# A change to a kernel

A Trainium2 kernel in Tile for eight cores. Each change is traced through the code before it is run; then its result is given, and at the end why.

## The inputs

From the reference program:

~~~python
D_MODEL = 1024
BATCH = 1
SEQ = 1024
DEPTH = 1
GRID_W = 64
N_HEADS = 8
HEAD_DIM = 64
ATTN_W = N_HEADS * HEAD_DIM
NA_WIN_H = 8
NA_WIN_W = 16
SSM_W = 512
SSM_GROUP = 16
SSM_GROUPS = SSM_W // SSM_GROUP
SSM_STATE = 64
N_DIR = 2
DT_MIN = 1e-3
DT_MAX = 1e-1
LAMBDA_RE_MAX = -1e-4
N_BRANCH = 2
IN_COLS = 3 * ATTN_W + SSM_W + N_BRANCH * D_MODEL
D_FF = 2816
PLE_DIM = 256
RMS_EPS = 1e-6
kernel_name = "hybrid_natten_s5_macaron_block"
~~~

The reference program's inputs, by name, type and shape, before any split over the cores:

~~~text
x: bfloat16 [1, 1024, 1024]
p: bfloat16 [1, 1, 1024, 256]
ffn1_norm: bfloat16 [1, 1024]
ffn1_w_gate: bfloat16 [1, 1024, 2816]
ffn1_w_up: bfloat16 [1, 1024, 2816]
ffn1_w_down: bfloat16 [1, 2816, 1024]
mix_norm: bfloat16 [1, 1024]
w_in: bfloat16 [1, 1024, 4096]
na_rpb: bfloat16 [1, 8, 15, 31]
ssm_lam_re: bfloat16 [1, 2, 32, 64]
ssm_lam_im: bfloat16 [1, 2, 32, 64]
ssm_log_dt: bfloat16 [1, 2, 32]
ssm_b_re: bfloat16 [1, 2, 32, 64, 16]
ssm_b_im: bfloat16 [1, 2, 32, 64, 16]
ssm_c_re: bfloat16 [1, 2, 32, 16, 64]
ssm_c_im: bfloat16 [1, 2, 32, 16, 64]
ssm_d: bfloat16 [1, 512]
ssm_glu_w: bfloat16 [1, 512, 512]
ssm_glu_b: bfloat16 [1, 512]
w_attn_out: bfloat16 [1, 512, 1024]
w_ssm_out: bfloat16 [1, 512, 1024]
w_out: bfloat16 [1, 1024, 1024]
ffn2_norm: bfloat16 [1, 1024]
ffn2_w_gate: bfloat16 [1, 1024, 2816]
ffn2_w_up: bfloat16 [1, 1024, 2816]
ffn2_w_down: bfloat16 [1, 2816, 1024]
ple_norm: bfloat16 [1, 1024]
ple_w_gate: bfloat16 [1, 1024, 1024]
ple_w_proj: bfloat16 [1, 256, 1024]
final_norm: bfloat16 [1024]
~~~

## The kernel

This version passes the check below. Parts that the changes do not touch are left out, as marked.

~~~python
import math
import ml_dtypes
import numpy as np
from concourse import bass, mybir
from concourse.libnrt import (
    PhysicalAddress,
    get_dma_mask_from_physical,
    logical_to_physical_core_id,
)
BF = mybir.dt.bfloat16
FH = mybir.dt.float16
F32 = mybir.dt.float32
# ... lines 13 to 18 left out
GROUPS = [list(range(8))]
NODE = 128
D = 1024
FT = 11
EPS = 1e-6
# ... lines 24 to 56 left out
def fl(t):
    return t.rearrange("p a b -> p (a b)")
class K:
    def __init__(self, tc, ins, outs):
        self.tc, self.nc, self.ins, self.out = tc, tc.nc, ins, outs[0]
    def pair_send(self, dst, src):
        tc = self.tc
        with tc.collective(replica_groups=GROUPS, shared_outs=[dst], sems=1,
                           alternate_barrier_sems=True) as cc:
            for arm in tc.SwitchCoreId([ET.Pool], n=NODE):
                ps = arm.pa.phys
                peer = PhysicalAddress.from_phys(ps ^ 1)
                cc.remote_dma(
                    dst, src, remote_sem=cc.sems[0], pid=peer.pnc, routing_id=peer.rid,
# ... lines 71 to 114 stand in the diff
        lo, hi = self.PARTS[i]
        if i == 0:
            self.ss = self.small.tile([128, 3], F32, name=f"ss_{name}")
            self.ms = self.small.tile([128, 3], F32, name=f"ms_{name}")
            self.junk = self.work.tile([128, D], BF, name="junk", tag="junk")
        ss, ms = self.ss, self.ms
        nc.scalar.activation(self.junk[:, lo:hi], h[:, lo:hi], AF.Square, accum_out=ss[:, i:i + 1],
                             scale=1.0 / 32)
        if i == 0:
            nc.gpsimd.tensor_scalar(ms[:, 0:1], ss[:, 0:1], EPS, None, ALU.add)
        else:
            nc.gpsimd.tensor_tensor(ms[:, i:i + 1], ss[:, i:i + 1], ms[:, i - 1:i], ALU.add)
    def rstd(self, ms, name):
# ... lines 128 to 150 stand in the diff
            self.nc.tensor.matmul(ps[:], lhsT=self.ident, rhs=self.cons[:], start=True, stop=True)
    CHUNKS = ((0, 2), (2, 4), (4, 6), (6, 8), (8, 11))
    def load_gu(self, f, chunks, gate=None):
        nc = self.nc
        g = self.ins[f + "_w_gate"][0].rearrange("(k p) c -> p k c", p=128)
        u = self.ins[f + "_w_up"][0].rearrange("(k p) c -> p k c", p=128)
        gu = {}
        for a, b in chunks:
            n, off = (b - a) * 128, 4096 * a
            for j, src in ((0, g), (1, u)):
                t = self.arA.tile([128, 8, n], BF, name=f"{f}_{j}_{a}", offset=off + 16 * n * j)
                if gate is not None:
                    gate(t[:, 0, 0:1])
                nc.sync.dma_start(out=t[:], in_=src[:, :, a * 128:b * 128])
# ... lines 165 to 176 left out
    def ffn(self, gu, wd, xT, recv, own=None, hooks={}, tail=None):
# ... lines 178 to 200 left out
        for f, ps in early:
# ... lines 202 to 204 left out
        for f in range(len(early), FT):
            ps = new(f)
# ... lines 207 to 210 left out
        send = self.work.tile([128, D], BF, name="send", tag="send")
# ... lines 212 to 214 left out
        for n in range(2):
            ns = slice(n * 512, n * 512 + 512)
# ... lines 217 to 223 left out
    def pieces(self, name, emit=None):
        tiles = []
        for i, (lo, hi) in enumerate(self.PARTS):
            t = (self.ps_b, self.ps_b, self.ps_a)[i].tile([128, hi - lo], F32, name=f"{name}{i}", tag="bba"[i])
            tiles.append(t)
            if emit:
                emit(t[:], lo, hi)
        return tiles
    def finish_ffn(self, ps, recv, res, name, after_recv=None):
        nc = self.nc
        xr = self.work.tile([128, D], F32, name="xr", tag="xr")
        nc.vector.scalar_tensor_tensor(xr[:], recv[:], 0.5, res, ALU.mult, ALU.add)
        if after_recv:
            after_recv(xr[:, 0:1])
        h = self.keep.tile([128, D], F32, name=name, tag="h", bufs=2)
        for i, (lo, hi) in enumerate(self.PARTS):
            nc.vector.scalar_tensor_tensor(h[:, lo:hi], ps[i][:], 0.5, xr[:, lo:hi], ALU.mult, ALU.add)
            self.rms_piece(h, i, name)
        return h, self.rstd(self.ms[:, 2:3], name)
# ... lines 243 to 255 stand in the diff
        dn = sp.tile([4, 16], BF, name="dn")
        G.dma_start(out=dn[:], in_=ins["ssm_d"][0].rearrange("(g i) -> g i", i=16))
        self.ssm_raw = (lamraw, ldt, craw, bnat, dn)
    def tmp(self, shape=(128, 8), dt=F32):
        self.n_tmp += 1
        return self.ssm.tile(list(shape), dt, name=f"sp{self.n_tmp}")
    def reduce_angle(self, a, shape, out=None):
        V, T = self.nc.vector, self.tmp
        u = T(shape) if out is None else out[0]
        V.tensor_scalar(u[:], a[:], 1.0 / TWO_PI, MAGIC, ALU.mult, ALU.add)
        V.tensor_scalar(u[:], u[:], MAGIC, None, ALU.subtract)
        r = T(shape) if out is None else out[1]
        src = a
        for c in (C1, C2, C3):
            V.scalar_tensor_tensor(r[:], u[:], -c, src[:], ALU.mult, ALU.add)
            src = r
        V.tensor_scalar(r[:], r[:], 3.1415925, -3.1415925, ALU.min, ALU.max)
        return r
    def ssm_prepare(self):
        nc, keep, sp, T = self.nc, self.keep, self.ssm, self.tmp
        V, G, idb = nc.vector, nc.gpsimd, self.ident
        self.n_tmp = 0
        lamraw, ldt, craw, bnat, dn = self.ssm_raw
# ... lines 279 to 290 left out
        G.tensor_copy(Y1b[:], Y1[:])
# ... lines 292 to 294 left out
        nc.scalar.activation(dt[:], ldt[:], AF.Exp)
# ... lines 296 to 300 left out
        nc.scalar.activation(mag[:], ld[:], AF.Exp)
        nc.scalar.activation(mag8[:], ld[:], AF.Exp, scale=8.0)
        r1 = self.reduce_angle(ang, (128, 8))
        th8 = T()
        V.tensor_scalar(th8[:], r1[:], 8.0, None, ALU.mult)
# ... lines 306 to 311 stand in the diff
        swap = sp.tile([128, 2, 64], BF, name="swapm")
        V.tensor_copy(swap[:, 0, :], idb[:, 64:128])
        V.tensor_copy(swap[:, 1, :], idb[:, 0:64])
        P = T((128, 2, 9, 8))
        V.memset(P[:, 0, 0, :], 1.0)
# ... lines 317 to 319 left out
        V.tensor_scalar(cos[:], sh2[:], -2.0, 1.0, ALU.mult, ALU.add)
        V.tensor_tensor(P[:, 0, 1, :], cos[:], mag[:], ALU.mult)
        V.tensor_tensor(P[:, 1, 1, :], sin[:], mag[:], ALU.mult)
        def cmul(dst_re, dst_im, ar, ai, br, bi, shape):
# ... lines 324 to 328 left out
            V.tensor_tensor(dst_re, t1[:], t2[:], ALU.subtract)
            V.tensor_tensor(dst_im, t3[:], t4[:], ALU.add)
        for m in (1, 2, 4):
            sl, lo = slice(m + 1, 2 * m + 1), slice(1, m + 1)
            bc = lambda q: P[:, q, m, :].unsqueeze(1).to_broadcast([128, m, 8])
            cmul(P[:, 0, sl, :], P[:, 1, sl, :], P[:, 0, lo, :], P[:, 1, lo, :], bc(0), bc(1),
                 (128, m, 8))
        A8 = keep.tile([128, 8, 128], F32, name="A8", tag="A8")
        nc.scalar.copy(A8[:], mag8[:].unsqueeze(2).to_broadcast([128, 8, 128]))
        V.memset(A8[:, :, 0:1], 0.0)
# ... lines 339 to 344 stand in the diff
        cT, dcol = sp.tile([128, 128], BF, name="cT"), sp.tile([128, 4], F32, name="dcol")
        V.tensor_copy(cT[:], tcx[:, 0, :])
        V.tensor_copy(dcol[:], tcx[:, 1, 0:4])
        l2, l2b, inv = T(), T(), T()
        V.tensor_tensor(l2[:], lre[:], lre[:], ALU.mult)
        V.tensor_tensor(l2b[:], lim, lim, ALU.mult)
        V.tensor_tensor(l2[:], l2[:], l2b[:], ALU.add)
        V.reciprocal(inv[:], l2[:])
        pm1, limn, cr, ci = T(), T(), T(), T()
        V.tensor_scalar(pm1[:], P[:, 0, 1, :], -1.0, None, ALU.add)
        V.tensor_scalar(limn[:], lim, -1.0, None, ALU.mult)
        cmul(cr[:], ci[:], pm1[:], P[:, 1, 1, :], lre[:], limn[:], (128, 8))
# ... lines 357 to 363 stand in the diff
        X2 = sp.tile([128, 8, 16], F32, name="X2")
        Y2 = sp.tile([128, 8, 16], F32, name="Y2")
        V.tensor_scalar(fl(X1[:]), cT[:], self.sgn_pm[:], None, ALU.mult)
        V.tensor_scalar(fl(X2[:]), sw[:, 0, :], -1.0, None, ALU.mult)
        V.tensor_scalar(fl(Y2[:]), sw[:, 1, :], self.sgn_mp[:], None, ALU.mult)
        b16 = lambda t: t.unsqueeze(2).to_broadcast([128, 8, 16])
# ... lines 370 to 375 left out
        BB1 = lin(Y1, cr, Y2, ci, ALU.add)
        yield
        BB2 = lin(Y2, cr, Y1, ci, ALU.subtract)
# ... lines 379 to 385 left out
        VB = sp.tile([128, 8, 8, 16], BF, name="VB")
# ... lines 387 to 417 left out
        yield
# ... lines 419 to 423 left out
        CM1 = keep.tile([128, 8, 8, 16], BF, name="CM1")
        CM2 = keep.tile([128, 8, 8, 16], BF, name="CM2")
        for CM, CL in ((CM1, CL1), (CM2, CL2)):
            G.tensor_copy(CM[:, 0:4], CL[:, 0:4, 1:9, :])
            G.tensor_copy(CM[:, 4:8], CL[:, 4:8, 1:9, :][:, :, ::-1])
        yield
        CSb = keep.tile([128, 2, 8, 128], BF, name="CSb")
        nc.scalar.activation(CSb[:, 1], pr[:], AF.Sin)
        nc.scalar.activation(rn[:], pr[:], AF.Sin, scale=0.5)
# ... lines 433 to 438 stand in the diff
            for s in range(8):
                nc.tensor.matmul(tz[:, g, s * 16:128], lhsT=Z[:, g, 112 - 16 * s:240 - 16 * s],
                                 rhs=CL1[:, g, 0:8 - s, :], start=s == 0, stop=False)
# ... lines 442 to 452 stand in the diff
            V.scalar_tensor_tensor(TZ[:, g, :], idb, dcol[:, g:g + 1], tz[:, g, :], ALU.mult, ALU.add)
        nc.scalar.copy(VM[:], tv[:])
        V.tensor_copy(VMS[:, :, 0:64], tv[:, :, 64:128])
        V.tensor_scalar(VMS[:, :, 64:128], tv[:, :, 0:64], -1.0, None, ALU.mult)
        yield
    def run(self):
        tc, nc, ins = self.tc, self.nc, self.ins
        from contextlib import ExitStack
        with ExitStack() as st:
            pool = lambda name, bufs=1, **kw: st.enter_context(tc.tile_pool(name=name, bufs=bufs, **kw))
            self.keep = keep = pool("keep")
            self.small = small = pool("small")
            self.work = work = pool("work")
            self.arW = arW = pool("arW")
            self.arA, self.arB = arA, arB = pool("arA"), pool("arB")
            PS = bass.MemoryType.PSUM
            self.ps_a = ps_a = pool("psa", 2, space=PS)
            self.ps_b = ps_b = pool("psb", 2, space=PS)
            self.ps_t = ps_t = pool("pst", 2, space=PS)
            st.enter_context(tc.manual_schedule(engines={ET.PE, ET.DVE, ET.Activation, ET.SP}))
            ssm_pool = tc.tile_pool(name="ssm", bufs=1)
            self.ssm = ssm_pool.__enter__()
# ... lines 475 to 481 stand in the diff
            nc.sync.dma_start(out=xo[:, 1, :], in_=ins["x"][0][bass.ds(128 - own_, 128), :])
            gu1 = self.load_gu("ffn1", self.CHUNKS[:1])
            g1raw = work.tile([8, 128], BF, name="g1raw")
            A.dma_start(out=g1raw[:], in_=ins["ffn1_norm"][0].rearrange("(k p) -> k p", p=128))
            self.ssm_load(A, G)
            gu1 |= self.load_gu("ffn1", self.CHUNKS[1:])
            wd1 = self.load_down("ffn1")
            win = ins["w_in"][0].rearrange("(k p) c -> p k c", p=128)
            wq = arW.tile([128, 8, 4, 64], BF, name="wq", offset=32768)
            for j, base in enumerate((0, 512, 1536, 1024)):
                nc.sync.dma_start(out=wq[:, :, j, :], in_=win[:, :, bass.ds(pid * 64 + base, 64)])
            wgt = [arW.tile([128, 8, 512], BF, name=f"wgt{n}", offset=8192 * n) for n in range(4)]
            def load_gates(ns):
                for n in ns:
                    nc.sync.dma_start(out=wgt[n][:], in_=win[:, :, 2048 + n * 512:2048 + (n + 1) * 512])
            load_gates((0, 1))
            self.ident = idb = cons[:, 0:128]
            self.identh = idh = keep.tile([128, 128], FH, name="identh")
            V.tensor_copy(idh[:], idb)
            self.mhalf = small.tile([128, 1], F32, name="mhalf")
            V.memset(self.mhalf[:], -0.5)
            self.sgn_pm = small.tile([128, 1], F32, name="sgn_pm")
            self.sgn_mp = small.tile([128, 1], F32, name="sgn_mp")
# ... lines 505 to 517 stand in the diff
            rx = []
            for s in range(2):
                A.activation(junk[:, 0:512], xo[:, s, 0:512], AF.Square, accum_out=sx[:, s:s + 1], scale=1.0 / 32)
                V.tensor_tensor_reduce(junk2[:, 0:512], xo[:, s, 512:1024], xo[:, s, 512:1024], 1.0 / D, EPS,
# ... lines 522 to 538 stand in the diff
            def other_gains():
                tgo = ps_t.tile([128, 28], BF, name="tgo", tag="tp")
                P_.transpose(tgo[:], graw[:], idb[0:28, 0:28])
                V.tensor_copy(gains[:], tgo[:])
                V.tensor_scalar(hglub[:], gains[:, 24:28], 0.5, None, ALU.mult)
            next(prep)
            next(prep)
            TE = keep.tile([128, 16, 64], BF, name="TE", tag="TE")
            BT = keep.tile([128, 9, 64], BF, name="BT")
            def bias_table():
                tr = ps_t.tile([31, 16], BF, name="trpb", tag="tp")
                P_.transpose(tr[:, 0:15], rpb[:], idb[0:15, 0:15])
                rpbT = work.tile([31, 15], BF, name="rpbT", tag="rpbT")
                V.tensor_copy(rpbT[:], tr[:, 0:15])
                return rpbT
            def bias_table2(rpbT):
                tb = ps_b.tile([128, 64, 16], F32, name="tbias", tag="b")
                for kc in range(64):
                    P_.matmul(tb[:, kc, 0:15], lhsT=cons[0:31, 192 + 63 - kc:192 + 191 - kc],
                              rhs=rpbT[:], start=True, stop=True)
                for hp, d0 in ((slice(0, 64), 0), (slice(64, 128), 1)):
                    mk = cons[hp, 128:192].unsqueeze(1).to_broadcast([64, 15, 64])
                    V.tensor_tensor(TE[hp, d0:d0 + 15, :], tb[hp, :, 0:15].rearrange("p k d -> p d k"),
                                    mk, ALU.add)
                G.memset(BT[0:64, 8, :], -1e30)
                G.memset(BT[64:128, 0, :], -1e30)
                G.tensor_copy(BT[0:64, 0:8, :], TE[0:64, 3:11, :])
# ... lines 566 to 583 stand in the diff
            uall = [arB.tile([128, 8, 4, 128], FH, name=f"uall{i}", offset=8192 * i) for i in range(2)]
            with tc.collective(replica_groups=GROUPS, shared_outs=[u[:] for u in uall], sems=2,
                               alternate_barrier_sems=True) as cc:
                ns_ = [cc.remote_dma_broadcast_einops(
                    uall[i][:].rearrange("p r k t -> p r (k t)"), fl(uT[:, 4 * i:4 * i + 4]),
                    remote_sem=cc.sems[i], repeat="R p f -> S p R f") for i in range(2)]
# ... lines 590 to 604 stand in the diff
            sP = arB.tile([64, 8, 128], BF, name="sP", offset=20480)
            U = keep.tile([128, 4, 128], BF, name="U")
            def gate_u(ap):
                G.tensor_copy(ap, uall[1][:, 0, 0, 0:1])
            def load_k(name, kt, cols, tag, gate):
                t = late.tile([128, kt, cols], BF, name=name, tag=tag)
                gate(t[:, 0, 0:1])
                nc.sync.dma_start(out=t[:], in_=ins[name][0].rearrange("(k p) c -> p k c", p=128))
                return t
            wglu = load_k("ssm_glu_w", 4, 512, "wglu", gate_u)
            wao = load_k("w_attn_out", 4, D, "wao", gate_u)
            pj = [ps_b.tile([128, 2, 512], F32, name=f"pj{j}", tag="b") for j in range(2)]
            def project(j, half):
                for n in range(2):
                    for k in range(4 * half, 4 * half + 4):
                        P_.matmul(pj[j][:, n, :], lhsT=wq[:, k, 2 * j:2 * j + 2, :],
                                  rhs=uall[half][:, 4 * n:4 * n + 4, k % 4, :],
                                  start=k == 0, stop=k == 7)
# ... lines 623 to 639 stand in the diff
            va = keep.tile([128, 8, 64], FH, name="va")
            geo, live = {}, {}
            for b in range(8):
                rs = min(max(2 * b - 4, 0), 8)
                geo[b] = (2 <= b <= 5, rs, 7 + rs - 2 * b)
            def scores(b):
                inner, rs, dr0 = geo[b]
                nk = 576 if inner else 512
                bias = fl(BT[:]) if inner else fl(TE[:])[:, dr0 * 64:dr0 * 64 + 512]
                S = ps_b.tile([128, D], F32, name="S", tag="b")
                for lo, hi in ((0, 512), (512, nk)):
                    if lo < hi:
                        P_.matmul(S[:, lo:hi], lhsT=qT[0:64, b * 128:(b + 1) * 128],
                                  rhs=kT[:, rs * 64 + lo:rs * 64 + hi], start=True, stop=False)
                        P_.matmul(S[:, lo:hi], lhsT=idb, rhs=bias[:, lo:hi], start=False, stop=True)
                mx = small.tile([128, 1], F32, name="mx", bufs=3)
# ... lines 656 to 660 left out
            def flip_p(b):
                inner = geo[b][0]
                P, sm = live[b]
                tp = ps_t.tile([128, 5, 128], FH, name="tpP", tag="tp")
# ... lines 665 to 674 left out
            def values(b):
                inner, rs, _ = geo[b]
# ... lines 677 to 681 left out
                if inner:
                    P_.matmul(O[:], lhsT=PT[0:64, 4, :], rhs=va[0:64, rs // 2 + 4, :],
                              start=False, stop=True)
                V.tensor_scalar(att[:, b, :], O[:], rc[:], None, ALU.mult)
            def transpose_v():
                tv = ps_t.tile([128, 8, 64], FH, name="tpv2", tag="tp")
                for j in range(8):
                    P_.transpose(tv[:, j, :], vT[64:128, j * 128:(j + 1) * 128], idh[64:128, 64:128])
                V.tensor_copy(va[:], tv[:])
            Ur = keep.tile([128, 4, 128], BF, name="Ur")
            vin = [arW.tile([128, 8, 128], F32, name="vin0", offset=25408),
                   work.tile([128, 8, 128], F32, name="vin1", tag="xr")]
            XX = [arW.tile([128, 8, 129], BF, name=f"XX{i}", offset=21248 + 2080 * i) for i in range(2)]
            zz = work.tile([128, 8, 128], F32, name="zz", tag="hT")
# ... lines 696 to 710 stand in the diff
            def unrotate(h):
                hs = slice(4 * h, 4 * h + 4)
                for q, eng in ((0, V), (1, G)):
                    o = XX[q][:, 0:4, 1:129] if h == 0 else XX[q][:, 4:8, 0:128][:, :, ::-1]
                    eng.tensor_tensor(o, zz[:, hs], CS[:, q, hs], ALU.mult)
            def ssm_out():
                Y = ps_a.tile([128, 4, 8, 16], F32, name="Y", tag="a")
                for g in range(4):
                    yo = fl(Y[:, g])
                    P_.matmul(yo, lhsT=U[:, g, :], rhs=TZ[:, g, :], start=True, stop=False)
                    for X, CM in ((XX[0], CM1), (XX[1], CM2)):
                        P_.matmul(yo, lhsT=X[:, g, 0:128], rhs=CM[:, g], start=False, stop=False)
# ... lines 723 to 729 stand in the diff
            G.tensor_copy(Ur[:], U[:, :, ::-1])
            def gate_s(ap):
                G.tensor_copy(ap, Ur[:, 0, 0:1])
            wso = load_k("w_ssm_out", 4, D, "wso", gate_s)
            wout = load_k("w_out", 8, D, "wout", gate_s)
            gu2 = self.load_gu("ffn2", self.CHUNKS[:2])
# ... lines 736 to 753 stand in the diff
                values(b)
            attr = arB.tile([128, 8, 64], BF, name="attr", offset=20480)
            yr = arB.tile([128, 8, 64], BF, name="yr", offset=21504)
            with tc.collective(replica_groups=GROUPS, shared_outs=[yr[:], attr[:]], sems=2,
                               alternate_barrier_sems=True) as cc:
                ny = cc.remote_dma_broadcast_einops(yr[:], gy[:], remote_sem=cc.sems[0],
                                                    rearrange="R (S c) t e -> S (c t) R e")
                na = cc.remote_dma_broadcast_einops(attr[:], att[:], remote_sem=cc.sems[1],
                                                    rearrange="R P S F -> S P R F")
                cc.wait_inc(cc.sems[0], ny, acquire=[yr[:]])
                cc.wait_inc(cc.sems[1], na, acquire=[attr[:]])
            four = work.tile([128, 4, 4, 128], BF, name="four", tag="hT")
            aT, yT, hy, y2 = (four[:, i] for i in range(4))
            gates(1)
            tY = ps_t.tile([128, 4, 128], BF, name="tY", tag="tp")
            for k in range(4):
                P_.transpose(tY[:, k, :], fl(yr[:])[:, k * 128:(k + 1) * 128], idb)
            V.tensor_copy(yT, tY[:])
            A.mul(hy, tY[:], 0.5)
            tA = ps_t.tile([128, 4, 128], BF, name="tA", tag="tp")
            for k in range(4):
                P_.transpose(tA[:, k, :], fl(attr[:])[:, k * 128:(k + 1) * 128], idb)
            V.tensor_copy(aT, tA[:])
            def gate_dma(ap):
                G.tensor_copy(ap, aT[:, 0, 0:1])
            gu2 |= self.load_gu("ffn2", self.CHUNKS[2:], gate_dma)
            zt = work.tile([128, 4, 128], F32, name="zt", tag="junk")
            glp = ps_a.tile([128, 4, 128], F32, name="gl", tag="a")
            for c in range(4):
                for k in range(4):
                    P_.matmul(glp[:, c, :], lhsT=wglu[:, k, c * 128:(c + 1) * 128], rhs=yT[:, k, :],
# ... lines 785 to 790 stand in the diff
            for src_, w, pp in ((aT, wao, (pa[:, 0:4], pa[:, 4:8])), (y2, wso, pb)):
                for c in range(8):
                    for k in range(4):
                        P_.matmul(pp[c // 4][:, c % 4, :], lhsT=w[:, k, c * 128:(c + 1) * 128], rhs=src_[:, k, :],
                                  start=k == 0, stop=k == 3)
            ma = work.tile([128, 8, 128], BF, name="ma", tag="hs")
            mb = work.tile([128, 8, 128], BF, name="mb", tag="send")
            mT = work.tile([128, 8, 128], BF, name="mT", tag="uT")
            hv = [slice(0, 4), slice(4, 8)]
            for h in hv:
                V.scalar_tensor_tensor(ma[:, h], tg[:, h], 1.0, pa[:, h], ALU.add, ALU.mult)
            for i, h in enumerate(hv):
                V.scalar_tensor_tensor(mb[:, h], tg[:, 8 + 4 * i:12 + 4 * i], 1.0, pb[i][:],
                                       ALU.add, ALU.mult)
                V.tensor_tensor(mT[:, h], ma[:, h], mb[:, h], ALU.add)
            po = self.pieces("po")
            h2 = keep.tile([128, D], F32, name="h2", tag="h", bufs=2)
            for ks in (range(0, 4), range(4, 8)):
                for (lo, hi), o in zip(self.PARTS, po):
                    for k in ks:
                        P_.matmul(o[:], lhsT=mT[:, k, :], rhs=wout[:, k, lo:hi], start=k == 0, stop=k == 7)
            self.warm(6)
            for i, (lo, hi) in enumerate(self.PARTS):
                V.scalar_tensor_tensor(h2[:, lo:hi], po[i][:], 0.5, h1[:, lo:hi], ALU.mult, ALU.add)
                self.rms_piece(h2, i, "f2")
# ... lines 816 to 822 stand in the diff
            wpg = arW.tile([128, 8, D], BF, name="wpg", offset=0)
            wgv = ins["ple_w_gate"][0].rearrange("(k p) c -> p k c", p=128)
            for n in range(2):
                nc.sync.dma_start(out=wpg[:, :, n * 512:(n + 1) * 512], in_=wgv[:, :, n * 512:(n + 1) * 512])
            wpp = late.tile([128, 4, D], BF, name="wpp", tag="wao")
            nc.sync.dma_start(out=wpp[:, 0:2, :], in_=ins["ple_w_proj"][0].rearrange("(k p) c -> p k c", p=128))
            fng = keep.tile([128, D], BF, name="fng", tag="TE")
            nc.sync.dma_start(out=fng[:], in_=ins["final_norm"][:].partition_broadcast(128))
            recv2 = keep.tile([128, D], BF, name="recv2", tag="recv")
            pT = work.tile([128, 2, 128], BF, name="pT")
            ppS = keep.tile([128, D], F32, name="ppS", tag="A8")
            def token_p():
                tpp = ps_t.tile([128, 2, 128], BF, name="tpp", tag="tp")
                for k in range(2):
                    P_.transpose(tpp[:, k, :], pt[:, k * 128:(k + 1) * 128], idb)
                A.copy(pT[:], tpp[:])
            def project_p():
                for n in range(2):
                    ns = slice(n * 512, n * 512 + 512)
                    pp = ps_t.tile([128, 512], F32, name="pproj", tag="tp")
                    for k in range(2):
                        P_.matmul(pp[:], lhsT=pT[:, k, :], rhs=wpp[:, k, ns], start=k == 0, stop=k == 1)
                    A.mul(ppS[:, ns], pp[:], 0.5)
            ps = self.ffn(gu2, wd2, x2T, recv2, own=x2o, hooks={8: token_p}, tail=project_p)
# ... lines 847 to 856 stand in the diff
            quarters = [slice(256 * i, 256 * i + 256) for i in range(4)]
            pg = [(ps_a, ps_b)[i % 2].tile([128, 256], F32, name=f"pgate{i}", tag="ab"[i % 2]) for i in range(4)]
            for i, ns in enumerate(quarters):
                for k in range(8):
                    P_.matmul(pg[i][:], lhsT=uP[:, k, :], rhs=wpg[:, k, ns], start=k == 0, stop=k == 7)
# ... lines 862 to 878 stand in the diff
~~~

## The check

Each version is built for the chip and then run in the instruction-level simulator with its race detector on. The run must end, and the outputs must be finite and agree with the reference within bounds. A version can fail by a data race, a semaphore race, a deadlock, NaN or inf, wrong values, a read of memory that it has not written, or a refusal by the build. The simulator fills memory that was never written with NaN and refuses most reads of bytes that still belong to an earlier tile. Tile gives a tile its slot at its first write; tiles of one tag take their slots in the order in which the code first writes them, while other ready work may be reordered; a deadlock over slots is found when the kernel is built.

## Change 1, to the kernel above

~~~diff
--- before.py
+++ after.py
@@ -71,44 +71,42 @@
                     dma_engine_mask=get_dma_mask_from_physical(ps, ps ^ 1),
                 )
             cc.wait_inc(cc.sems[0], 16, acquire=[dst])
-    def gather_out(self, hg, ms, pid):
+    def gather_out(self, hg, ss, ms, pid):
         tc, nc = self.tc, self.nc
-        got = self.arA.tile([128, 8, D], BF, name="got", offset=0)
-        gms = self.small.tile([128, 8], F32, name="gms")
-        hv = [slice(0, 512), slice(512, 1024)]
+        got = self.arA.tile([128, 8, D + 2], BF, name="got", offset=0)
+        cols = (slice(0, 512), slice(512, 768), slice(768, D + 2))
         parts = ((0, 2), (2, 4), (4, 6), (6, 8))
-        with tc.collective(replica_groups=GROUPS, shared_outs=[got[:], gms[:]], sems=6,
+        with tc.collective(replica_groups=GROUPS, shared_outs=[got[:]], sems=6,
                            alternate_barrier_sems=True) as cc:
             for arm in tc.SwitchCoreId([ET.Pool], n=NODE):
                 r = arm.logical % 8
                 phys = [logical_to_physical_core_id(arm.logical - r + i) for i in range(8)]
                 mask = [get_dma_mask_from_physical(p, phys[0]) for p in phys]
                 root = PhysicalAddress.from_phys(phys[0])
-                def put(dst, src, sem):
-                    cc.remote_dma(dst, src, remote_sem=cc.sems[sem], pid=root.pnc, routing_id=root.rid,
-                                  dma_engine_mask=mask[r])
-                put(got[:, r, hv[0]], hg[:, hv[0]], 0)
-                put(got[:, r, hv[1]], hg[:, hv[1]], 2 + r // 2)
-                put(gms[:, r:r + 1], ms, 1)
+                def put(i, sem):
+                    cc.remote_dma(got[:, r, cols[i]], hg[:, cols[i]], remote_sem=cc.sems[sem], pid=root.pnc,
+                                  routing_id=root.rid, dma_engine_mask=mask[r])
+                put(0, 0)
+                put(1, 1)
+                nc.gpsimd.tensor_tensor(ms[:, 3:4], ss[:, 3:4], ms[:, 2:3], ALU.add)
+                nc.gpsimd.tensor_tensor(hg[:, D:D + 2].bitcast(F32), ms[:, 3:4], self.mhalf[:], ALU.pow)
+                put(2, 2 + r // 2)
                 if r == 0:
                     bits = [m.bit_count() for m in mask]
-                    cc.wait_inc(cc.sems[0], sum(bits), acquire=[got[:, :, hv[0]]])
-                    cc.wait_inc(cc.sems[1], sum(bits), acquire=[gms[:]])
+                    for i in range(2):
+                        cc.wait_inc(cc.sems[i], sum(bits), acquire=[got[:, :, cols[i]]])
                     for i, (a, b) in enumerate(parts):
-                        cc.wait_inc(cc.sems[2 + i], sum(bits[a:b]), acquire=[got[:, a:b, hv[1]]])
+                        cc.wait_inc(cc.sems[2 + i], sum(bits[a:b]), acquire=[got[:, a:b, cols[2]]])
         o = self.out[0].rearrange("(r p) f -> p r f", r=8)
         with tc.If(pid == 0):
-            rs = self.small.tile([128, 8], F32, name="rs")
-            nc.gpsimd.tensor_tensor(rs[:], gms[:], self.mhalf[:].to_broadcast([128, 8]), ALU.pow)
-            fin = [self.arA.tile([128, b - a, D], BF, name=f"fin{a}", offset=16384 + 2048 * a)
-                   for a, b in parts]
-            for i, (a, b) in enumerate(parts):
-                for q in range(a, b):
-                    if q in (1, 5, 7):
-                        nc.scalar.mul(fin[i][:, q - a, :], got[:, q, :], rs[:, q:q + 1])
-                    else:
-                        nc.vector.tensor_scalar(fin[i][:, q - a, :], got[:, q, :], rs[:, q:q + 1], None, ALU.mult)
-                nc.sync.dma_start(out=o[:, a:b], in_=fin[i][:])
+            for q in range(8):
+                fin = self.arA.tile([128, D], BF, name=f"fin{q}", offset=16896 + 2048 * q)
+                rs = got[:, q, D:D + 2].bitcast(F32)
+                if q in (1, 4, 6):
+                    nc.scalar.mul(fin[:], got[:, q, 0:D], rs)
+                else:
+                    nc.vector.tensor_scalar(fin[:], got[:, q, 0:D], rs, None, ALU.mult)
+                nc.sync.dma_start(out=o[:, q], in_=fin[:])
     PARTS = ((0, 512), (512, 768), (768, 1024))
     def rms_piece(self, h, i, name):
         nc = self.nc
@@ -128,23 +126,31 @@
         r = self.small.tile([128, 1], F32, name=f"rstd_{name}")
         self.nc.gpsimd.tensor_tensor(r[:], ms, self.mhalf[:], ALU.pow)
         return r
-    def norm_T(self, h, gain, dst3, name, r, split=True):
+    def scaled(self, h, r, tag="hs", split=True):
         nc = self.nc
-        hs = self.work.tile([128, D], FH, name="hs", tag="hs")
+        hs = self.work.tile([128, D], FH, name="hs", tag=tag)
         nc.vector.tensor_scalar(hs[:, 0:512], h[:, 0:512], r[:], None, ALU.mult)
         if split:
             nc.scalar.mul(hs[:, 512:1024], h[:, 512:1024], r[:])
         else:
             nc.vector.tensor_scalar(hs[:, 512:1024], h[:, 512:1024], r[:], None, ALU.mult)
-        cut = 5
+        return hs
+    def flip(self, hs):
         tp = [self.ps_t.tile([128, 8, 128], FH, name=f"tp{i}", tag="tp") for i in range(2)]
         for k in range(8):
-            nc.tensor.transpose(tp[k >= cut][:, k, :], hs[:, k * 128:(k + 1) * 128], self.identh[:])
-        for a, b in ((0, 2), (2, cut)):
+            self.nc.tensor.transpose(tp[k >= 5][:, k, :], hs[:, k * 128:(k + 1) * 128], self.identh[:])
+        return tp
+    def gained(self, tp, gain, dst3):
+        nc = self.nc
+        for a, b in ((0, 2), (2, 5)):
             nc.vector.tensor_tensor(dst3[:, a:b, :], tp[0][:, a:b, :],
                                     gain[:, a:b].unsqueeze(2).to_broadcast([128, b - a, 128]), ALU.mult)
-        for k in range(cut, 8):
+        for k in range(5, 8):
             nc.scalar.activation(dst3[:, k, :], tp[1][:, k, :], AF.Copy, scale=gain[:, k:k + 1])
+    def norm_T(self, h, gain, dst3, r):
+        self.gained(self.flip(self.scaled(h, r)), gain, dst3)
+    def table(self, func):
+        self.nc.scalar.activation(self.idle[:], self.mhalf[:], func)
     def warm(self, n):
         ps = self.ps_a.tile([128, 512], F32, name="warm", tag="a")
         for _ in range(n):
@@ -243,13 +249,13 @@
     def ssm_load(self, A, G):
         ins, sp = self.ins, self.ssm
         lamraw = sp.tile([8, 2, 64], BF, name="lamraw")
-        bnat = self.work.tile([8, 2, 1024], BF, name="bnat", tag="xr")
-        for j, n in ((0, "ssm_b_re"), (1, "ssm_b_im")):
-            G.dma_start(out=bnat[:, j, :], in_=ins[n][0].rearrange("d g p i -> (d g) (p i)"))
         for j, n in ((0, "ssm_lam_re"), (1, "ssm_lam_im")):
             A.dma_start(out=lamraw[:, j, :], in_=ins[n][0].rearrange("d g p -> (d g) p"))
         ldt = sp.tile([128, 8], BF, name="ldt")
         A.dma_start(out=ldt[:], in_=ins["ssm_log_dt"][0].rearrange("d g -> (d g)").partition_broadcast(128))
+        bnat = self.work.tile([8, 2, 1024], BF, name="bnat", tag="xr")
+        for j, n in ((0, "ssm_b_re"), (1, "ssm_b_im")):
+            A.dma_start(out=bnat[:, j, :], in_=ins[n][0].rearrange("d g p i -> (d g) (p i)"))
         craw = sp.tile([128, 2, 64], BF, name="craw")
         for j, n in ((0, "ssm_c_re"), (1, "ssm_c_im")):
             G.dma_start(out=craw[:, j, :], in_=ins[n][0].rearrange("d g o p -> (d g o) p"))
@@ -306,6 +312,7 @@
         r8 = self.reduce_angle(th8, (128, 8))
         yield
         sin, sh = T(), T()
+        self.table(AF.Silu)
         nc.scalar.activation(sin[:], r1[:], AF.Sin)
         nc.scalar.activation(sh[:], r1[:], AF.Sin, scale=0.5)
         yield
@@ -339,6 +346,7 @@
         yield
         d8 = sp.tile([4, 8, 16], BF, name="d8")
         V.tensor_copy(d8[:], dn[:].unsqueeze(1).to_broadcast([4, 8, 16]))
+        yield
         tcx = self.ps_t.tile([128, 8, 128], BF, name="tpc", tag="tp")
         nc.tensor.transpose(tcx[:, 0, :], fl(craw[:]), idb)
         nc.tensor.transpose(tcx[:, 1, 0:4], fl(d8[:]), idb[0:4, 0:4])
@@ -357,7 +365,7 @@
         V.tensor_tensor(cr[:], cr[:], inv[:], ALU.mult)
         V.tensor_tensor(ci[:], ci[:], inv[:], ALU.mult)
         yield
-        sw = self.ps_b.tile([128, 2, 128], F32, name="sw", tag="b")
+        sw = self.ps_t.tile([128, 2, 128], F32, name="sw", tag="tp")
         nc.tensor.matmul(sw[:, 0, :], lhsT=fl(swap[:]), rhs=cT[:], start=True, stop=True)
         nc.tensor.matmul(sw[:, 1, :], lhsT=fl(swap[:]), rhs=fl(Y1b[:]), start=True, stop=True)
         X1 = sp.tile([128, 8, 16], F32, name="X1")
@@ -433,6 +441,11 @@
         V.tensor_tensor(rn[:], rn[:], rn[:], ALU.mult)
         V.tensor_scalar(CSb[:, 0], rn[:], -2.0, 1.0, ALU.mult, ALU.add)
         yield
+        VM = keep.tile([128, 8, 128], BF, name="VM")
+        VMS = keep.tile([128, 8, 128], BF, name="VMS")
+        tv = self.ps_a.tile([128, 8, 128], BF, name="tpv", tag="a")
+        for k in range(8):
+            nc.tensor.transpose(tv[:, k, :], fl(VB[:, k]), idb)
         TZ = keep.tile([128, 4, 128], BF, name="TZ")
         tz = self.ps_a.tile([128, 4, 128], F32, name="tz", tag="a")
         for g in range(4):
@@ -442,11 +455,6 @@
             for s in range(8):
                 nc.tensor.matmul(tz[:, g, 0:(s + 1) * 16], lhsT=Z[:, 4 + g, 112 - 16 * s:240 - 16 * s],
                                  rhs=CLr[:, g, 7 - s:8, :], start=False, stop=s == 7)
-        VM = keep.tile([128, 8, 128], BF, name="VM")
-        VMS = keep.tile([128, 8, 128], BF, name="VMS")
-        tv = self.ps_t.tile([128, 8, 128], BF, name="tpv", tag="tp")
-        for k in range(8):
-            nc.tensor.transpose(tv[:, k, :], fl(VB[:, k]), idb)
         self.ssm_m = (CM1, CM2, TZ, VM, VMS, CSb, A8)
         yield
         for g in range(4):
@@ -475,7 +483,7 @@
             P_, V, A, G = nc.tensor, nc.vector, nc.scalar, nc.gpsimd
             self.cons = cons = keep.tile([128, 512], BF, name="cons")
             A.dma_start(out=cons[:], in_=nc.inline_tensor(_constants(), name="c_all")[:])
-            pid = nc.partition_id()
+            pid = nc.sync.partition_id()
             own_ = (pid % 2) * 128
             xo = keep.tile([128, 2, D], BF, name="xo", tag="xo")
             nc.sync.dma_start(out=xo[:, 0, :], in_=ins["x"][0][bass.ds(own_, 128), :])
@@ -505,13 +513,13 @@
             for t, s in ((self.sgn_pm, 1.0), (self.sgn_mp, -1.0)):
                 V.memset(t[0:64], s)
                 V.memset(t[64:128], -s)
+            self.idle = small.tile([128, 1], F32, name="idle")
             prep = self.ssm_prepare()
-            self.warm(8)
+            self.warm(5)
             next(prep)
-            tgn = ps_b.tile([128, 8], BF, name="tgain", tag="b")
+            tgn = ps_t.tile([128, 8], BF, name="tgain", tag="tp")
             P_.transpose(tgn[:], g1raw[:], idb[0:8, 0:8])
             g1 = keep.tile([128, 8], F32, name="g1")
-            V.tensor_copy(g1[:], tgn[:])
             junk = work.tile([128, D], BF, name="junkx", tag="junk")
             junk2 = work.tile([128, D], BF, name="junky", tag="send")
             sx, mx_ = small.tile([128, 2], F32, name="sx"), small.tile([128, 2], F32, name="mx_")
@@ -522,17 +530,20 @@
                                        ALU.mult, ALU.add, accum_out=mx_[:, s:s + 1])
                 G.tensor_tensor(sx[:, s:s + 1], sx[:, s:s + 1], mx_[:, s:s + 1], ALU.add)
                 rx.append(self.rstd(sx[:, s:s + 1], f"x{s}"))
+            V.tensor_copy(g1[:], tgn[:])
             xT = work.tile([128, 2, 8, 128], FH, name="xT", tag="xT")
+            hsx = [self.scaled(xo[:, s, :], rx[s], tag=("hs", "uT")[s], split=s == 1) for s in range(2)]
             for s in range(2):
-                self.norm_T(xo[:, s, :], g1, xT[:, s], f"x{s}", rx[s], split=s == 1)
+                self.gained(self.flip(hsx[s]), g1, xT[:, s])
             graw = work.tile([28, 128], BF, name="graw")
-            for i, n in enumerate(("mix_norm", "ffn2_norm", "ple_norm", "ssm_glu_b")):
-                nk = 4 if i == 3 else 8
-                G.dma_start(out=graw[8 * i:8 * i + nk, :], in_=ins[n][0].rearrange("(k p) -> k p", p=128))
             rpb = work.tile([15, 31], BF, name="rpb")
-            G.dma_start(out=rpb[:], in_=ins["na_rpb"][0][0])
             pt = work.tile([128, 256], BF, name="pt")
-            G.dma_start(out=pt[:], in_=ins["p"][0][0])
+            def late_loads():
+                for i, n in enumerate(("mix_norm", "ffn2_norm", "ple_norm", "ssm_glu_b")):
+                    nk = 4 if i == 3 else 8
+                    G.dma_start(out=graw[8 * i:8 * i + nk, :], in_=ins[n][0].rearrange("(k p) -> k p", p=128))
+                G.dma_start(out=rpb[:], in_=ins["na_rpb"][0][0])
+                G.dma_start(out=pt[:], in_=ins["p"][0][0])
             gains = keep.tile([128, 28], F32, name="gains")
             gm, g2, gp = (gains[:, 8 * i:8 * i + 8] for i in range(3))
             hglub = keep.tile([128, 4], F32, name="hglub")
@@ -566,18 +577,19 @@
                 G.tensor_copy(BT[64:128, 1:9, :], TE[64:128, 4:12, :])
             step = lambda: next(prep)
             box = []
-            hooks = {f: step for f in range(0, 9)}
-            hooks[10] = lambda: (step(), other_gains(), box.append(bias_table()))
+            hooks = {f: step for f in range(1, 10)}
+            hooks[0] = lambda: (late_loads(), step())
+            hooks[10] = lambda: (step(), self.table(AF.Exp), other_gains(), box.append(bias_table()))
             recv1 = keep.tile([128, D], BF, name="recv1", tag="recv")
             ps = self.ffn(gu1, wd1, xT, recv1, own=xT[:, 0], hooks=hooks, tail=lambda: bias_table2(box[0]))
             step()
-            dst = wgt[2]
+            pid = nc.partition_id()
             def after_recv(t):
                 A.copy(wgt[2][:, 0, 0:1], t)
                 load_gates((2, 3))
             h1, r1 = self.finish_ffn(ps, recv1, xo[:, 0, :], "h1", after_recv)
             uT = work.tile([128, 8, 128], FH, name="uT", tag="uT")
-            self.norm_T(h1[:], gm, uT, "m", r1)
+            self.norm_T(h1[:], gm, uT, r1)
             step()
             ssm_pool.__exit__(None, None, None)
             late = st.enter_context(tc.tile_pool(name="late", bufs=1, reuse_waits="tile"))
@@ -590,15 +602,15 @@
                 for i in range(2):
                     cc.wait_inc(cc.sems[i], ns_[i], acquire=[uall[i][:]])
             tg = work.tile([128, 16, 128], BF, name="tg", tag="xT")
-            def gates(n, lo=0, hi=4):
-                ps = ps_a.tile([128, 4, 128], F32, name="gps", tag="a")
+            def gates(n, lo=0, hi=4, pool=ps_a, tag="a"):
+                ps = pool.tile([128, 4, 128], F32, name="gps", tag=tag)
                 for c in range(lo, hi):
                     for k in range(8):
                         P_.matmul(ps[:, c, :], lhsT=wgt[n][:, k, c * 128:(c + 1) * 128], rhs=uT[:, k, :],
                                   start=k == 0, stop=k == 7)
                 A.activation(tg[:, 4 * n + lo:4 * n + hi, :], ps[:, lo:hi], AF.Tanh, scale=0.5)
-            gates(2)
-            gates(3)
+            gates(2, pool=ps_b, tag="b")
+            gates(3, pool=ps_b, tag="b")
             qT = arB.tile([128, 1024], FH, name="qv", offset=16384)
             vT = qT
             kT = arB.tile([64, 1024], FH, name="kT", offset=18432)
@@ -623,17 +635,18 @@
             project(1, 0)
             project(0, 0)
             project(1, 1)
-            V.tensor_copy(sP[:].rearrange("p t (n c) -> p n t c", n=2),
-                          pj[1][0:64].rearrange("p n (c t) -> p n t c", t=8))
+            for n in range(2):
+                V.tensor_copy(sP[:, :, n * 64:(n + 1) * 64], pj[1][0:64, n].rearrange("p (c t) -> p t c", t=8))
+                A.copy(vT[64:128, n * 512:(n + 1) * 512], pj[1][64:128, n])
             sd = nc.dram_tensor("s_scratch", [64, 1024], BF)
             nc.sync.dma_start(out=sd[:], in_=fl(sP[:]))
             sdv = sd[:].rearrange("(g i) (t c) -> t i g c", i=16, t=8)
             for t in range(8):
-                (nc.sync, A)[t % 2].dma_start(out=U[t * 16:(t + 1) * 16], in_=sdv[t])
-            A.copy(vT[64:128, :].rearrange("p (n t) -> p n t", n=2), pj[1][64:128])
+                (nc.sync, G)[t % 2].dma_start(out=U[t * 16:(t + 1) * 16], in_=sdv[t])
             project(0, 1)
-            A.mul(qT[0:64, :].rearrange("p (n t) -> p n t", n=2), pj[0][0:64], 0.125)
-            V.tensor_copy(kT[:].rearrange("p (n t) -> p n t", n=2), pj[0][64:128])
+            for n in range(2):
+                A.mul(qT[0:64, n * 512:(n + 1) * 512], pj[0][0:64, n], 0.125)
+                V.tensor_copy(kT[:, n * 512:(n + 1) * 512], pj[0][64:128, n])
             CM1, CM2, TZ, VM, VMS, CS, A8 = self.ssm_m
             att = late.tile([128, 8, 64], BF, name="att")
             gy = late.tile([128, 8, 64], BF, name="gy")
@@ -696,15 +709,15 @@
             for q in range(2):
                 G.memset(XX[q][:, 0:4, 0:1], 0.0)
                 G.memset(XX[q][:, 4:8, 128:129], 0.0)
-            def state_inputs(h):
+            def state_input(h, i):
                 hs = slice(4 * h, 4 * h + 4)
-                for i in range(2):
-                    Vp = ps_a.tile([128, 4, 128], F32, name=f"V{i}{h}", tag="a")
-                    for g in range(4):
-                        P_.matmul(Vp[:, g, :], lhsT=(VM, VMS)[i][:, 4 * h + g, :],
-                                  rhs=(U, Ur)[h][:, g, :], start=True, stop=True)
-                    V.tensor_tensor(vin[i][:, hs], Vp[:], CS[:, i, hs], ALU.mult)
-                G.tensor_tensor(vin[0][:, hs], vin[0][:, hs], vin[1][:, hs], ALU.add)
+                Vp = ps_a.tile([128, 4, 128], F32, name=f"V{i}{h}", tag="a")
+                for g in range(4):
+                    P_.matmul(Vp[:, g, :], lhsT=(VM, VMS)[i][:, 4 * h + g, :],
+                              rhs=(U, Ur)[h][:, g, :], start=True, stop=True)
+                V.tensor_tensor(vin[i][:, hs], Vp[:], CS[:, i, hs], ALU.mult)
+                if i:
+                    G.tensor_tensor(vin[0][:, hs], vin[0][:, hs], vin[1][:, hs], ALU.add)
             def scan(h):
                 hs = slice(4 * h, 4 * h + 4)
                 V.tensor_tensor_scan(fl(zz[:, hs]), fl(A8[:, hs]), fl(vin[0][:, hs]), 0.0, ALU.mult, ALU.add)
@@ -723,7 +736,7 @@
                         P_.matmul(yo, lhsT=X[:, 4 + g, 1:129], rhs=CM[:, 4 + g], start=False,
                                   stop=X is XX[1])
                 return Y
-            gates(0)
+            gates(0, 0, 2)
             scores(0)
             transpose_v()
             scores(1)
@@ -736,18 +749,24 @@
             def finish_y():
                 Y = ssm_out()
                 A.activation(gy[:].rearrange("p t (g o) -> p g t o", g=4), Y[:], AF.Gelu_apprx_tanh)
+            before = {
+                2: lambda: state_input(0, 1),
+                3: lambda: state_input(1, 1),
+            }
             extra = {
                 0: lambda: None,
-                1: lambda: state_inputs(0),
-                2: lambda: (state_inputs(1), scan(0)),
-                3: lambda: (scan(1), unrotate(0)),
-                4: lambda: unrotate(1),
-                5: lambda: self.warm(1),
+                1: lambda: state_input(0, 0),
+                2: lambda: state_input(1, 0),
+                3: lambda: scan(0),
+                4: lambda: (scan(1), unrotate(0), self.warm(1)),
+                5: lambda: (unrotate(1), self.warm(1)),
                 6: finish_y,
                 7: lambda: None,
             }
+            gates(0, 2, 4)
             for b in range(8):
                 flip_p(b)
+                before.get(b, lambda: None)()
                 if b < 6:
                     scores(b + 2)
                 extra[b]()
@@ -785,6 +804,7 @@
                               start=k == 0, stop=k == 3)
             for c in range(4):
                 A.activation(zt[:, c, :], glp[:, c, :], AF.Tanh, bias=hglub[:, c:c + 1], scale=0.5)
+            self.table(AF.Silu)
             V.scalar_tensor_tensor(fl(y2), fl(zt[:]), 1.0, fl(hy), ALU.add, ALU.mult)
             pa = ps_b.tile([128, 8, 128], F32, name="pa", tag="b")
             pb = [ps_a.tile([128, 4, 128], F32, name=f"pb{i}", tag="a") for i in range(2)]
@@ -816,7 +836,7 @@
             r2 = self.rstd(self.ms[:, 2:3], "f2")
             x2T = work.tile([128, 2, 8, 128], FH, name="x2T", tag="xT")
             x2o = work.tile([128, 8, 128], FH, name="x2o", tag="uT")
-            self.norm_T(h2[:], g2, x2o, "f2", r2)
+            self.norm_T(h2[:], g2, x2o, r2)
             self.pair_send(fl(x2T[:, 1]), fl(x2o[:]))
             G.tensor_copy(x2T[:, 0], x2o[:])
             wd2 = self.load_down("ffn2", lambda ap: G.tensor_copy(ap, x2T[:, 1, 0, 0:1]))
@@ -847,10 +867,10 @@
             self.warm(8)
             h3, r3 = self.finish_ffn(ps, recv2, h2[:], "h3")
             uP = work.tile([128, 8, 128], FH, name="uP", tag="uT")
-            self.norm_T(h3[:], gp, uP, "ple", r3)
+            self.norm_T(h3[:], gp, uP, r3)
             sg = keep.tile([128, D], F32, name="sg", tag="xo")
             h4 = keep.tile([128, D], F32, name="h4", tag="h", bufs=2)
-            hg = work.tile([128, D], BF, name="hg", tag="send")
+            hg = work.tile([128, D + 2], BF, name="hg", tag="hg")
             junk = work.tile([128, D], BF, name="junk4", tag="junk")
             ss = small.tile([128, 4], F32, name="ss4")
             ms = small.tile([128, 4], F32, name="ms4")
@@ -862,17 +882,23 @@
             def square(i):
                 ns = quarters[i]
                 A.activation(junk[:, ns], h4[:, ns], AF.Square, accum_out=ss[:, i:i + 1], scale=1.0 / 32)
+            def gain(eng, i):
+                eng.tensor_tensor(hg[:, quarters[i]], h4[:, quarters[i]], fng[:, quarters[i]], ALU.mult)
             for i, ns in enumerate(quarters):
                 A.activation(sg[:, ns], pg[i][:], AF.Tanh, scale=0.5)
                 if i:
                     square(i - 1)
                 V.scalar_tensor_tensor(sg[:, ns], sg[:, ns], 1.0, ppS[:, ns], ALU.add, ALU.mult)
+                if i == 3:
+                    gain(V, 2)
                 V.tensor_tensor(h4[:, ns], sg[:, ns], h3[:, ns], ALU.add)
-                V.tensor_tensor(hg[:, ns], h4[:, ns], fng[:, ns], ALU.mult)
+                if i < 2:
+                    gain(G, i)
             square(3)
-            V.tensor_scalar(ms[:, 0:1], ss[:, 0:1], EPS, None, ALU.add)
-            for i in range(1, 4):
-                V.tensor_tensor(ms[:, i:i + 1], ss[:, i:i + 1], ms[:, i - 1:i], ALU.add)
-            self.gather_out(hg, ms[:, 3:4], pid)
+            gain(V, 3)
+            G.tensor_scalar(ms[:, 0:1], ss[:, 0:1], EPS, None, ALU.add)
+            for i in range(1, 3):
+                G.tensor_tensor(ms[:, i:i + 1], ss[:, i:i + 1], ms[:, i - 1:i], ALU.add)
+            self.gather_out(hg, ss, ms, pid)
 def kernel(tc, ins, outs):
     K(tc, ins, outs).run()
~~~

### Trace

1. Hunks in order.
 - `gather_out`: `got` becomes [128,8,1026] BF; `gms` and the root's pow go. `ms[:,3:4]` and the pow are computed in the arm, into `hg[:, D:D+2].bitcast(F32)`. Eight `fin` tiles start at 16896.
 - `norm_T` is split into `scaled`, `flip`, `gained`; `table` is added.
 - `ssm_load`: `bnat` moves to the ACT queue.
 - `ssm_prepare`: a `table(AF.Silu)`, one more `yield`, `sw` to `ps_t`, `tv` to `ps_a` ahead of `tz`.
 - `run`: `pid` on sync, later on all engines; `tgn` to `ps_t`, `g1` copied later; `hs` tiles under tags hs and uT; `late_loads` in hook 0; one more hook step; gates 2 and 3 in `ps_b`; projection copies per half; odd `U` loads on Pool; `gates(0)` split; `state_input` split; tail with `gain` and `hg` under its own tag.

2. Gather layout. A row of `got` is 2052 bytes, eight rows 16416, under 16896. The last `fin` ends at 16896 + 16384 = 33280, within the arena that already holds `gu` up to 45056. The fp32 view of row q starts at 2052q + 2048: 2048, 10256 for q=4, 16412 for q=7, all multiples of 4. The alignment rule in the Trainium skill's SBUF page holds. `hg`'s view starts at 2048, also aligned.

3. Gather semaphores. Core r raises sems 0 and 1 once each and 2 + r//2 once: cores 0,1 use 2; 4,5 use 4; 6,7 use 5. The root waits for `sum(bits)` on 0 and 1 and `sum(bits[a:b])` on the pair's semaphore. Six semaphores cover indices 0 to 5. `cols` covers 0:512, 512:768, 768:1026, and every slice is acquired before `fin` reads `got[:, q, 0:D]` and the appended scalar. No increment meets another's wait.

4. Could `put(2)` leave before the pow lands? The DMA page of the Trainium skill gives no order to a DMA from queue position alone, so a semaphore must join them. `hg[:, D:D+2]` is written through the same tile that `hg[:, cols[2]]` reads, and both are traced in the same arm; the dependence is on overlapping bytes 2048..2051, and Tile emits that wait. `ss[:,3:4]` comes from `square(3)` on ACT and `ms[:,2:3]` from the Pool loop `range(1, 3)`, both traced earlier. `put(0)` and `put(1)` read columns 0:768, disjoint from the pow's write.

5. Who writes each quarter of `hg`? i=0 and i=1: `gain(G, i)` after that quarter's `h4`. At i=3, `gain(V, 2)`, whose `h4` was written on the trip before. After the loop `gain(V, 3)`. All 1024 columns are written, and two more by the pow. Pool operands are SBUF only, so the PSUM ban is not met. `fng` was loaded long before.

6. Sending fp32 bits as two BF elements: the low half, read as bf16, can have an exponent of all ones, about one value in 256. With 128 × 8 scalars some such patterns are likely. The move is a same-dtype copy, BF to BF, and both consumers take the fp32 view, so arithmetic never sees the half-words. Values survive; whether a finiteness check looks at copied bf16 bytes is not settled by the printed lines. A small risk stays.

7. Yields. Before, `next(prep)` ran 3 times, hooks 0..8 and 10 gave 10, then 2: 15. Now 3 + (0, 1..9, 10 = 11) + 2 = 16, matching the one added `yield`. So the `tv`/`tz` segment is still the step after `ffn`, and the TZ/VM copies the step after `norm_T`.

8. Slots of tag a there. The third output piece sits in `ps_a` (`"bba"`) until `finish_ffn`. `tv` takes the second slot; `tz` must wait for the third piece. Does that close a cycle? PE stalls at `tz` until DVE reads `ps[2]` in `finish_ffn`. DVE has no instruction in the `tv`/`tz` segment ahead of that read; its inputs are the pieces, which PE wrote before `tv`, and `recv`, sent earlier. DVE proceeds, the slot frees, PE resumes, and `norm_T`'s transposes follow. The last step then reads `tv` and `tz`. A stall, no cycle.

9. Tag tp. `tgn` holds one slot; `V.tensor_copy(g1[:], tgn[:])` precedes both `scaled` calls on DVE and needs only the transpose. `flip` for s=0 then takes two slots; `gained` frees both, by DVE and ACT, before s=1 needs them. `g1` is written before `gained` reads it. `sw` (1024 bytes, one bank) is read by `X2`, `Y2` in its own segment, after `tcx` was copied out. Slots come back in order.

10. Other memory. The `hs` tile for s=1 under tag uT is 2048 bytes, like the later `uT`, and its last readers are the transposes. `hg` adds one small tile; the total cannot be formed. `graw`, `rpb` are loaded at hook 0 and read at hook 10; `pt` in ffn2. `idle` is written from `mhalf`, after its memset, and never read.

11. Projection and states. For n=1, `sP[:, :, 64:128]` is [64,8,64] and the source `(c t)` with t=8 gives the same shape; both old halves are covered. DVE and ACT reads of one `pj` tile are serialized per bank. `state_input(0,0)` at b=1, (0,1) and (1,0) at b=2, (1,1) and `scan(0)` at b=3, `scan(1)` and `unrotate(0)` at b=4, `unrotate(1)` at b=5, `finish_y` at b=6. Each scan follows its Pool add. `gates(0,0,2)` and `(0,2,4)` write and read only their own chunks, filling `tg[:,0:4]`.

12. Queues and registers. Dynamic offsets from the first `pid` are used by `nc.sync` only; `nc.partition_id()` is rebound before `tc.If(pid == 0)`. `bnat` on ACT is legal if the input is bf16, as the neighbouring `lamraw` load into BF on that queue suggests.

13. Weighing. No certain fault was met. The riskiest new access is `put(2)` reading the pow's result in the arm, closed by the shared-tile overlap that Tile tracks; next is the bf16 carriage of fp32 bits, closed for values by the two bitcasts. The forecast is a pass, with NaN detection and in-arm ordering as the remaining doubts.

Verdict before the run: it passes the check (chance of passing: 68 in 100).

### Result

The version produced NaN or inf.

~~~text
concourse.bass_interp.WorkerFailure: Worker process crashed during simulation: 2 (exit code 1), 4 (exit code 1)
Worker 2 raised bass_rust.NonfiniteError: hg_2517 has 1 nan elements, 0.0030281007751937986%
(The other workers' errors are in this exception's `raised`, and on stderr.)
~~~

## Trying a fix

Step 6 names it: `put(2, ...)` reads `hg[:, cols[2]]` as BF. The message's 1 in 0.0030281% is 33024 elements, 128 × 258, exactly that slice. One half-word of a pow result reads as NaN. The copy can carry whole fp32 words on both sides instead.

~~~diff
--- before.py
+++ after.py
@@ -85,6 +85,7 @@
                 root = PhysicalAddress.from_phys(phys[0])
                 def put(i, sem):
-                    cc.remote_dma(got[:, r, cols[i]], hg[:, cols[i]], remote_sem=cc.sems[sem], pid=root.pnc,
-                                  routing_id=root.rid, dma_engine_mask=mask[r])
+                    cc.remote_dma(got[:, r, cols[i]].bitcast(F32), hg[:, cols[i]].bitcast(F32),
+                                  remote_sem=cc.sems[sem], pid=root.pnc, routing_id=root.rid,
+                                  dma_engine_mask=mask[r])
                 put(0, 0)
                 put(1, 1)
~~~

Each fp32 word now takes its exponent from a finite BF element or is the finite pow result, so no source word reads as NaN or inf. Widths 512, 256 and 258 are even, and starts and the 2052-byte rows are multiples of 4. Bytes, counts and semaphores stay. Doubts are whether a remote destination accepts the view and whether a fault at the root was hidden. Chance of passing: 86 in 100.

The patched version passed the check.

The pass confirms that the BF reading of the sent words was what the check refused; the patched version was not run on a chip. The patch sends the same bytes with the same counts and order, so it only quiets the check. It gives up no overlap and no part of the change. The views on the slices of `put(0, 0)` and `put(1, 1)`, and the view on the destination alone, were not tested separately. Declaring `hg` and `got` as F32 tiles with BF views for the gains would be another place.

## Why change 1 failed

The deciding rule, that a send's source is checked for finiteness in the type of the view it is given, is inferred from the message's element count and from the pass with the fp32 views. The low 16 bits of an fp32 number are arbitrary, and as bf16 about one pattern in 256 has an all-ones exponent. Read as fp32, a pair of BF elements takes its exponent from the upper one, so pairs of finite BF elements are finite too.

Before the change the scalar went out as `ms` into `gms`, both F32 tiles, so its halves were never read alone.

On a chip the send is a same-dtype copy of bytes and both uses take the fp32 view, so only the checker objects.

The trace in hindsight. Step 6 found the mechanism and computed the rate correctly, then left it as "a small risk" because "whether a finiteness check looks at copied bf16 bytes is not settled by the printed lines". Step 13 closed it "for values by the two bitcasts", which says nothing of the send between them: its source `hg[:, cols[i]]` carries no bitcast. The patched version puts one there.

The check asks for finite outputs, and its list of failures names NaN or inf without limiting it to outputs. The step's own numbers should have weighed heavily: 1024 scalars at one in 256 give about four bad patterns over the eight cores, so escaping them all is about a 2% chance. A typed check would thus almost surely fire.

Step 3's "The root waits" is also loose. `cc.wait_inc` only declares a count; the later reads of the acquired slices wait for it. Step 3 also left out cores 2 and 3, which use semaphore 3; the finding there stands.

To carry over. When a change packs fp32 bits into columns of a bf16 tile, check every access that still takes them as bf16, DMA sends included: this simulator rejected a remote send whose source held a low half that reads as NaN. Multiply the rate of one in 256 by the number of scalars before calling the risk small.
